# A change to a kernel

A Trainium2 kernel in Tile. Each change is traced through the code before it is run; then its result is given, and at the end why.

## The inputs

From the reference program:

~~~python
D_MODEL = 1024
BATCH = 1
SEQ = 1024
DEPTH = 1
MEM_LEN = 256
HEAD_DIM = 64
NSA_HEADS = 8
NSA_GROUPS = 2
NSA_HPG = NSA_HEADS // NSA_GROUPS
NSA_WIDTH = NSA_HEADS * HEAD_DIM
KV_WIDTH = NSA_GROUPS * HEAD_DIM
CMP_BLOCK = 32
CMP_STRIDE = 16
CMP_HIDDEN = 256
SLC_BLOCK = 64
SLC_TOPK = 16
WINDOW = 512
NSA_Q_BLOCK = 64
FORCE = 1e6
CONV_WIDTH = 512
CONV_KSIZE = 31
MEM_HEADS = 4
MEM_HEAD_DIM = 128
MEM_WIDTH = MEM_HEADS * MEM_HEAD_DIM
N_BRANCH = 3
D_FF = -(-8 * D_MODEL // (3 * 256)) * 256
IN_COLS = NSA_WIDTH + 6 * KV_WIDTH + 3 * NSA_HEADS + 2 * CONV_WIDTH + MEM_WIDTH + N_BRANCH * D_MODEL
RMS_EPS = 1e-6
LN_EPS = 1e-5
kernel_name = "nsa_conformer_memxattn_gated_hybrid"
_drawn_inputs = setup_inputs
def setup_inputs(seed: int = 0) -> dict:
    key = jax.random.key(seed)
    k = jax.random.split(key, 24)
    f32 = jnp.float32
    L = DEPTH
    def nrm(kk, shape, fan_in):
        return jax.random.normal(kk, shape, f32) * (fan_in ** -0.5)
    def gain(kk, shape):
        return 1.0 + 0.02 * jax.random.normal(kk, shape, f32)
    def small(kk, shape):
        return 0.01 * jax.random.normal(kk, shape, f32)
    return {
        "x": jax.random.normal(k[0], (BATCH, SEQ, D_MODEL), f32),
        "mem": jax.random.normal(k[1], (BATCH, MEM_LEN, D_MODEL), f32),
        "norm_mix": gain(k[2], (L, D_MODEL)),
        "w_in": nrm(k[3], (L, D_MODEL, IN_COLS), D_MODEL),
        "nsa_qk_norm": gain(k[4], (L, 4, HEAD_DIM)),
        "cmp_pos": 2.0 * small(k[5], (L, 2, CMP_BLOCK, HEAD_DIM)),
        "cmp_w1": nrm(k[6], (L, 2, CMP_BLOCK * HEAD_DIM, CMP_HIDDEN), CMP_BLOCK * HEAD_DIM),
        "cmp_w2": nrm(k[7], (L, 2, CMP_HIDDEN, HEAD_DIM), CMP_HIDDEN),
        "w_nsa_out": nrm(k[8], (L, NSA_WIDTH, D_MODEL), NSA_WIDTH),
        "conv_w": nrm(k[9], (L, CONV_KSIZE, 1, CONV_WIDTH), CONV_KSIZE),
        "conv_b": small(k[10], (L, CONV_WIDTH)),
        "conv_ln_g": gain(k[11], (L, CONV_WIDTH)),
        "conv_ln_b": small(k[12], (L, CONV_WIDTH)),
        "w_conv_out": nrm(k[13], (L, CONV_WIDTH, D_MODEL), CONV_WIDTH),
        "norm_mem": gain(k[14], (L, D_MODEL)),
        "w_mem_kv": nrm(k[15], (L, D_MODEL, 2 * MEM_WIDTH), D_MODEL),
        "mem_qk_norm": gain(k[16], (L, 2, MEM_HEAD_DIM)),
        "w_mem_out": nrm(k[17], (L, MEM_WIDTH, D_MODEL), MEM_WIDTH),
        "w_out": nrm(k[18], (L, D_MODEL, D_MODEL), D_MODEL),
        "norm_ffn": gain(k[19], (L, D_MODEL)),
        "w_gate": nrm(k[20], (L, D_MODEL, D_FF), D_MODEL),
        "w_up": nrm(k[21], (L, D_MODEL, D_FF), D_MODEL),
        "w_down": nrm(k[22], (L, D_FF, D_MODEL), D_FF),
    }
def setup_inputs(seed=0):
    import zlib
    import numpy as np
    out = dict(_drawn_inputs(seed))
    spreads = {}
    factors = {'norm_mix': 6.408,
     'nsa_qk_norm': 8.0,
     'cmp_pos': 31.723,
     'conv_b': 39.999,
     'conv_ln_g': 32.906,
     'conv_ln_b': 182.206,
     'norm_mem': 8.0,
     'mem_qk_norm': 8.0,
     'norm_ffn': 14.336}
    for name, (base, spread) in spreads.items():
        noise = np.random.default_rng([zlib.crc32(name.encode()), seed]).standard_normal(out[name].shape)
        drawn = base * np.exp(spread * noise) if base else spread * noise
        out[name] = __import__('jax').numpy.asarray(drawn.astype(out[name].dtype))
    for name, factor in factors.items():
        out[name] = (out[name] * factor).astype(out[name].dtype)
    return out
~~~

## The kernel

This version passes the check below. Parts that the changes do not touch are left out, as marked.

~~~python
from contextlib import ExitStack
import concourse.bass as bass
import concourse.tile as tile
from concourse import mybir
from concourse.masks import make_identity
from concourse._compat import with_exitstack
F32 = mybir.dt.float32
F32R = mybir.dt.float32r
BF16 = mybir.dt.bfloat16
AF = mybir.ActivationFunctionType
OP = mybir.AluOpType
AX = mybir.AxisListType
PSUM = bass.MemoryType.PSUM
DRAM = bass.MemoryType.DRAM
P = 128
S = 1024
D = 1024
NT = S // P
KT = D // P
FF = 2816
MEM = 256
NEG = -1.0e30
BIG = 3.0e38
RMS_EPS = 1e-6
LN_EPS = 1e-5
C_Q, C_KC, C_VC, C_KV, C_G, C_A, C_AG, C_QM, C_GM = 0, 512, 640, 768, 1280, 1304, 1816, 2328, 2840
TAPS = 31
FILL, TAP = 2000000, 1000000
ORDER = mybir.DependencyInfo(mybir.DependencyClass.NoSync, mybir.DependencyReason.DATA)
N_EARLY = 12
WB, SPREAD = 6, 84
TAP_LEAD = 12
N_MAIN, N_W, N_F = 16, 3, 2
@with_exitstack
def hybrid_layer_kernel(
    ctx: ExitStack, tc, x, mem, norm_mix, w_in, nsa_qk_norm, cmp_pos, cmp_w1, cmp_w2, w_nsa_out,
    conv_w, conv_b, conv_ln_g, conv_ln_b, w_conv_out, norm_mem, w_mem_kv, mem_qk_norm, w_mem_out,
    w_out, norm_ffn, w_gate, w_up, w_down, out,
):
    nc = tc.nc
    x, mem, out = x[0], mem[0], out[0]
    w_in, w_mem_kv, w_out = w_in[0], w_mem_kv[0], w_out[0]
    w_gate, w_up, w_down = w_gate[0], w_up[0], w_down[0]
    cp = ctx.enter_context(tc.tile_pool(name="consts", bufs=1))
    slabs = ctx.enter_context(tc.tile_pool(name="slabs", bufs=N_MAIN))
    wsp = ctx.enter_context(tc.tile_pool(name="wsp", bufs=N_W))
    wfp = ctx.enter_context(tc.tile_pool(name="wfp", bufs=N_F))
    stage = ctx.enter_context(tc.tile_pool(name="stage", bufs=2))
    t4p = ctx.enter_context(tc.tile_pool(name="t4p", bufs=4))
    t2p = ctx.enter_context(tc.tile_pool(name="t2p", bufs=6))
    fstp = ctx.enter_context(tc.tile_pool(name="fstp", bufs=1))
    fzp = ctx.enter_context(tc.tile_pool(name="fzp", bufs=2))
    smp = ctx.enter_context(tc.tile_pool(name="smp", bufs=12))
    cnt = [3, 2, 2]
    psp = [ctx.enter_context(tc.tile_pool(name=f"psp{i}", bufs=c, space=PSUM)) for i, c in enumerate(cnt)]
    pfp = ctx.enter_context(tc.tile_pool(name="pfp", bufs=8 - sum(cnt), space=PSUM))
    drp = ctx.enter_context(tc.tile_pool(name="drp", bufs=1, space=DRAM))
    count = [0]
    def nm(s):
        count[0] += 1
        return f"{s}_{count[0]}"
    def slab(shape, dt=F32R):
        return slabs.tile([P] + shape, dt, tag="slab", name=nm("slab"))
    def wslab(shape, dt=F32R):
        return wsp.tile([P] + shape, dt, tag="wsl", name=nm("wsl"))
    def fslab(shape, dt=F32R):
        return wfp.tile([P] + shape, dt, tag="fsl", name=nm("fsl"))
    turn = [0, 0, 0]
    def anyslab(shape, dt=F32R):
        turn[0] += 1
        return (fslab if turn[0] % 5 in (2, 4) else wslab)(shape, dt)
    def t4(shape, dt=F32):
        return t4p.tile([P] + shape, dt, tag="t4", name=nm("t4"))
    def t2(shape, dt=F32, p=P):
        return t2p.tile([p] + shape, dt, tag="t2", name=nm("t2"))
    def small(n):
        if n > 8:
            return smp.tile([P, n], F32, tag="smw", name=nm("smw"), bufs=3)
        return smp.tile([P, n], F32, tag="sm", name=nm("sm"))
    order = [i for j in range(max(cnt)) for i, c in enumerate(cnt) if j < c]
    def bank(shape, dt=F32, p=P, at=None):
        if at is None:
            turn[1] += 1
            at = order[turn[1] % len(order)]
        return psp[at].tile([p] + shape, dt, tag=f"ps{at}", name=nm("ps"))
    def fbank(shape, dt=F32, p=P):
        return pfp.tile([p] + shape, dt, tag="pf", name=nm("pf"))
    def anybank(shape, dt=F32, p=P):
        turn[2] += 1
        j = turn[2] % 8
        return fbank(shape, dt, p) if j == 7 else bank(shape, dt, p, order[j])
    def const(shape, dt, name, p=P):
        return cp.tile([p] + shape, dt, tag=name, name=name)
    class low:
        def __init__(self, by):
            self.by = by
        def __enter__(self):
            self.was = tc.cur_priority
            tc.cur_priority = self.was + self.by
        def __exit__(self, *a):
            tc.cur_priority = self.was
    def sub(eng, o, a, b):
        eng.tensor_tensor(o, a, b, op=OP.subtract)
    def split(hi, lo, src, eng=None):
        m = nc.scalar.copy(hi, src)
        return m, (eng or nc.vector).tensor_tensor(lo, src, hi.bitcast(F32), op=OP.subtract)
    roots = []
    def recip_rms(ss, n, eps, w):
        r = small(w)
        roots.append(nc.scalar.activation(r, ss, AF.Sqrt, scale=1.0 / n, bias=eps).ins)
        q = small(w)
        nc.vector.reciprocal(q, r)
        return q
    products = []
    def mm(o, a, b, start, stop):
        m = nc.tensor.matmul(o, a, b, start=start, stop=stop)
        n = 1
        for d in o.shape[1:]:
            n *= d
        products.append((m.ins, n if a.dtype == F32R else 4 * n))
        return m
    def mm3(o, ah, al, bh, bl, start, stop):
        first = mm(o, ah, bh, start, False)
        mm(o, ah, bl, False, False)
        mm(o, al, bh, False, stop)
        return first
    warm = small(1)
    nc.vector.memset(warm, 1.0)
    nc.scalar.activation(warm, warm, AF.Sqrt)
    eye = t2([P])
    make_identity(nc, eye)
    identr = const([P], F32R, "identr")
    nc.vector.tensor_copy(identr, eye)
    ident = identr.bitcast(F32)
    ones = const([P], F32, "ones")
    nc.vector.memset(ones, 1.0 / 512)
    strip = const([768], BF16, "strip")
    nc.gpsimd.memset(strip, 0.0)
    nc.gpsimd.affine_select(strip[:, :P], strip[:, :P], pattern=[[1, P]], base=0, channel_multiplier=-1,
                            compare_op=OP.is_gt, fill=NEG)
    nc.gpsimd.affine_select(strip[:, 640:], strip[:, 640:], pattern=[[-1, P]], base=0, channel_multiplier=1,
                            compare_op=OP.is_ge, fill=NEG)
    cmask = const([NT, 64], BF16, "cmask")
    nc.gpsimd.memset(cmask, 0.0)
    nc.gpsimd.affine_select(cmask, cmask, pattern=[[P, NT], [-16, 64]], base=-31, channel_multiplier=1,
                            compare_op=OP.is_ge, fill=NEG)
    rowok = const([1], F32, "rowok")
# ... lines 148 to 154 left out
    w2s = const([2, 2, 64], F32, "w2s")
    gsb = const([NT, 24], F32, "gsb")
    rqm = const([NT, 4], F32, "rqm")
    rqn = const([NT, 8], F32, "rqn")
    klast = const([2, P], F32R, "klast")
    vcmp = const([2, P], F32R, "vcmp")
    pd = drp.tile([2, 4, 2, 4, 32, 4, P], F32, tag="pd", name="pd")
    zd = drp.tile([3, KT, P, S], F32, tag="zd", name="zd")
    ud = drp.tile([4, P, S], F32, tag="ud", name="ud")
    od = drp.tile([4, P, S], F32, tag="od", name="od")
    md = drp.tile([4, P, 2, S], F32, tag="md", name="md")
    qraw = drp.tile([2, NT, P, 512], F32, tag="qraw", name="qraw")
    qt_m = drp.tile([NT, 4, 32, 4, P], F32, tag="qt_m", name="qt_m")
    qt_n = drp.tile([NT, 2, 2, 32, 4, P], F32, tag="qt_n", name="qt_n")
    gcol = const([2 * KT], F32, "gcol")
    def follow(m, i, why):
        tc.add_manual_dep(m.ins, i.name, ORDER, reason=why)
    his = []
    def norm_row(v, after=None):
        ss = small(1)
        m = nc.scalar.activation(t2([D], BF16), v, AF.Square, accum_out=ss)
        if after is not None:
            follow(m, after, "squares between casts")
        r = recip_rms(ss, D, RMS_EPS, 1)
        nc.vector.tensor_scalar(v, v, r, None, op0=OP.mult)
    def turn_pair(src, g0, dests, after=None):
        for kp in range(4):
            b = turned_pair([src[:, tt, :] for tt in range(2)], kp, after)
            hi, lo = dests(kp)
            for kk in range(2):
                g = gcol[:, g0 + 2 * kp + kk:g0 + 2 * kp + kk + 1]
                his.append(nc.scalar.activation(hi[:, kk], b[:, kk], AF.Copy, scale=g).ins)
                nc.vector.scalar_tensor_tensor(lo[:, kk], b[:, kk], g, hi[:, kk].bitcast(F32), op0=OP.mult,
                                               op1=OP.subtract)
    def turned_pair(js, kp, after=None):
        b = bank([2, 256])
        for kk in range(2):
            k = 2 * kp + kk
            for tt in range(2):
                m = nc.tensor.transpose(b[:, kk, tt * P:(tt + 1) * P], js[tt][:, k * P:(k + 1) * P], ident)
                if after is not None:
                    follow(m, after, "tiles by turns with products")
        return b
    XN = [[None] * 4 for _ in range(2)]
    def xn(hl, k, half, a=0, b=512):
        return XN[half][k // 2][:, hl, k % 2, a:b]
    def rows2(src, r0):
        xs = slab([2, D], F32)
        for tt in range(2):
            nc.sync.dma_start(xs[:, tt, :], src[r0 + tt * P:r0 + (tt + 1) * P, :])
        return xs
    def rows_x(tp):
        for tt in range(2):
            norm_row(xin[tp][:, tt, :], his[-1] if tp else None)
    def turn_x(tp):
        half, q = tp // 2, tp % 2
        if q == 0:
            for kp in range(4):
                XN[half][kp] = slab([2, 2, 512])
        turn_pair(xin[tp], 0, lambda kp: tuple(XN[half][kp][:, hl, :, q * 256:(q + 1) * 256] for hl in range(2)),
                  products[-1][0] if tp else None)
    def unit(src, shape, alloc=wslab, eng=None, load=False):
        if alloc is fslab:
            st = fstp.tile([P] + shape, F32, tag="fst", name=nm("fst"))
        else:
            st = stage.tile([P] + shape, F32, tag="st", name=nm("st"))
        ld = nc.sync.dma_start(st, src)
        w = alloc([2] + shape)
        split(w[:, 0], w[:, 1], st, eng)
        return (w, ld.ins) if load else w
    def col_unit(w, c0, n=P, alloc=wslab, eng=None, load=False):
        return unit(w[:, c0:c0 + n].rearrange("(k p) c -> p k c", p=P), [w.shape[0] // P, n], alloc, eng,
                    load)
    def row_units(w, c0, alloc=wslab, eng=None):
        return [unit(w[u * 512:(u + 1) * 512, c0:c0 + 256].rearrange("(k p) c -> p k c", p=P), [4, 256], alloc, eng)
                for u in range(2)]
    def chan_proj(w, half, act=xn, n=P, alloc=bank):
        o = alloc([512])
        for k in range(KT):
            mm3(o[:n], w[:, 0, k, :], w[:, 1, k, :], act(0, k, half), act(1, k, half), k == 0, k == KT - 1)
        return o
    def tok_proj(ws, tp, act=xn, alloc=bank, between=None):
        o = alloc([2, 256])
        for tt in range(2):
            if tt == 1 and between is not None:
                between()
            t = 2 * tp + tt
            half, a = t // 4, (t % 4) * P
            for k in range(KT):
                w = ws[k // 4]
                mm3(o[:, tt, :], act(0, k, half, a, a + P), act(1, k, half, a, a + P), w[:, 0, k % 4, :],
                    w[:, 1, k % 4, :], k == 0, k == KT - 1)
        return o
    def wide_unit(w, c0, u, alloc=wslab):
        st = stage.tile([P, 2, 512], F32, tag="st", name=nm("st"))
        nc.sync.dma_start(st, wide_rows(w, c0, u))
        if alloc is t4:
            w_ = (t4([2, 512], F32R), t4([2, 512], F32R))
        else:
            w_ = alloc([2, 2, 512])
            w_ = (w_[:, 0], w_[:, 1])
        split(w_[0], w_[1], st)
        return w_
    def wide_rows(w, c0, u):
        return w[u * 256:(u + 1) * 256, c0:c0 + 512].rearrange("(k p) c -> p k c", p=P)
    def wide_proj(ws, t):
        o = bank([512])
        half, a = t // 4, (t % 4) * P
        if t == 0 and len(products) == 0:
            for k0 in (0, 4):
                for hx, hw in ((0, 0), (1, 0), (0, 1)):
                    for k in range(k0, k0 + 4):
                        mm(o, xn(hx, k, half, a, a + P), ws[k // 2][hw][:, k % 2, :], k + hx + hw == 0,
                           k == KT - 1 and hw == 1)
            return o
        for k in range(KT):
# ... lines 271 to 273 left out
    def queries(ws, t, j, stat):
        h = stat.shape[2]
        ps = wide_proj(ws, t)
        raw, sq = t2([512]), t2([h, 512 // h])
        m = nc.scalar.copy(raw, ps)
        if j == 0:
            follow(m, roots[-1], "behind the next rows' roots")
        nc.sync.dma_start(qraw[j, t], raw)
        nc.scalar.activation(sq, ps.rearrange("p (h d) -> p h d", h=h), AF.Square)
        nc.vector.tensor_reduce(stat[:, t, :], sq, axis=AX.X, op=OP.add)
    def stat_rms(stat):
        nc.scalar.activation(stat, stat, AF.Sqrt, scale=stat.shape[2] / 512.0, bias=RMS_EPS)
        nc.vector.reciprocal(stat, stat)
# ... lines 287 to 303 left out
    def heads_norm(v, qn):
        a, h, d = v.shape[1:]
        sq = t2([a, h, d])
        nc.scalar.activation(sq, v, AF.Square)
        ss = small(a * h)
        nc.vector.tensor_reduce(ss, sq.rearrange("p a h d -> p (a h) d"), axis=AX.X, op=OP.add)
        r = recip_rms(ss, d, RMS_EPS, a * h)
        rb = r.rearrange("p (a h) -> p a h", a=a)[:, :, :, None].to_broadcast([P, a, h, d])
        nc.vector.tensor_tensor(qn, v, rb, op=OP.mult)
    def gain_mul(t, g):
        a, h, d = t.shape[1:]
        nc.vector.tensor_tensor(t, t, g[:, None, None, :].to_broadcast([P, a, h, d]), op=OP.mult)
# ... lines 316 to 320 left out
    nc.sync.dma_start(rows[KT:, :], norm_mem.rearrange("o (k p) -> (o k) p", p=P))
    b = bank([2 * KT])
    nc.tensor.transpose(b, rows, ident[:2 * KT, :2 * KT])
    nc.vector.tensor_copy(gcol, b)
# ... lines 325 to 339 left out
    rows_x(1)
    for t in range(NT):
        queries(ws, t, 0, rqm)
        if t % 2 == 0 and t < NT - 2:
            turn_x(t // 2 + 1)
            if t // 2 + 2 < 4:
# ... lines 346 to 353 left out
    nc.sync.dma_start(rows[TAPS + 2:TAPS + 3, :], conv_ln_b)
    b = bank([4, TAPS + 3])
    for ct in range(4):
        nc.tensor.transpose(b[:, ct, :], rows[:, ct * P:(ct + 1) * P], ident[:TAPS + 3, :TAPS + 3])
    nc.vector.tensor_copy(cw, b)
    prow = t2([2, P], p=16)
    nc.sync.dma_start(prow, cmp_pos[0].rearrange("s (m a) d -> m s (a d)", a=2))
    b = bank([2, 16])
    for s in range(2):
        nc.tensor.transpose(b[:, s, :], prow[:, s, :], ident[:16, :16])
# ... lines 364 to 366 left out
    def tap(ct, s):
        u, acc = U[ct][:, 0], U[ct][:, 1]
        if s == 0:
            return nc.vector.tensor_scalar(acc, u, cw[:, ct, 30:31], cw[:, ct, 31:32], op0=OP.mult, op1=OP.add)
        return nc.vector.scalar_tensor_tensor(acc[:, s:], u[:, :S - s], cw[:, ct, 30 - s:31 - s], acc[:, s:],
                                              op0=OP.mult, op1=OP.add)
# ... lines 373 to 387 left out
    st = stage.tile([P, KT, 24], F32, tag="st", name=nm("st"))
# ... lines 389 to 393 left out
    for half in range(2):
        c = slice(half * 512, (half + 1) * 512)
        ps = bank([512])
        for k in range(KT):
            for hl in range(2):
                mm(ps[:56], wg[:, k, 0:56], xn(hl, k, half), k == 0 and hl == 0, k == KT - 1 and hl == 1)
        nc.scalar.copy(gT[:24, c], ps[32:56])
        nc.vector.tensor_tensor(gT[:24, c], ps[:24], gT[:24, c], op=OP.add)
        nc.scalar.activation(gT[:24, c], gT[:24, c], AF.Sigmoid)
    b = bank([NT, 24])
    for t in range(NT):
        nc.tensor.transpose(b[:, t, :], gT[:24, t * P:(t + 1) * P], ident[:24, :24])
    nc.vector.tensor_copy(gsb, b)
    def compress_in(kind, c0):
        w = col_unit(w_in, c0)
        raw = t4([2, 512])
        for half in range(2):
            ps = chan_proj(w, half)
            for g in range(2):
                for par in range(2):
                    o = raw[par * 64:(par + 1) * 64, g, half * 256:(half + 1) * 256]
                    i = ps[g * 64:(g + 1) * 64, par::2]
                    nc.scalar.copy(o, i)
        rv = raw.rearrange("p g (i m) -> p m g i", m=8)
        AB = slab([2, 8, 2, 64], F32)
        A, B = AB[:, 0], AB[:, 1]
# ... lines 420 to 425 left out
    def compress(kind, A, B):
        ph = [bank([P]) for _ in range(2)]
        for q in range(2):
            w1 = wslab([8, 256], F32)
            nc.sync.dma_start(w1, cmp_w1[0, kind, q * 1024:(q + 1) * 1024, :].rearrange("(m p) j -> p m j", p=P))
            src = B if q else A
            for m in range(8):
                for j in range(2):
                    mm(ph[j], w1[:, m, j * P:(j + 1) * P], src[:, m], q == 0 and m == 0, q == 1 and m == 7)
        hT = t2([2, P])
        for j in range(2):
            nc.scalar.activation(hT[:, j, :], ph[j], AF.Gelu_apprx_tanh)
        return hT
    def compress_out(kind, hT, after=None):
        o = bank([64])
        for j in range(2):
            m = mm(o, hT[:, j, :], w2s[:, kind, j, :], j == 0, j == 1)
# ... lines 443 to 458 left out
    def turn_keys(cat, after):
        b = bank([P], F32R)
        follow(nc.tensor.transpose(b, cat.rearrange("p a d -> p (a d)"), identr), after, "turned behind products")
        nc.vector.tensor_copy(klast[:, :, 0:64], b.rearrange("p (g c) -> p g c", g=2).bitcast(F32))
# ... lines 463 to 470 left out
    MN = [slab([2, 4, 256]) for _ in range(2)]
    turn_pair(xs, KT, lambda kp: tuple(MN[kp // 2][:, hl, 2 * (kp % 2):2 * (kp % 2) + 2, :] for hl in range(2)))
    def mn(hl, k, half, a, b):
        return MN[k // 4][:, hl, k % 4, a:b]
    KM = slab([2, 4, 256])
    VM = slab([2, 2, 512])
    for hp in range(2):
        ps = tok_proj(row_units(w_mem_kv, hp * 256), 0, mn).rearrange("p t (h d) -> p t h d", h=2)
        if hp == 0:
            turn_keys(cat, products[-1][0])
            compress_out(1, hv, products[-1][0])
        kn = t2([2, 2, P])
        heads_norm(ps, kn)
        gain_mul(kn, gm[:, 1, :])
        b = bank([2, 256])
        for h in range(2):
            for tt in range(2):
                nc.tensor.transpose(b[:, h, tt * P:(tt + 1) * P], kn[:, tt, h, :], ident)
        split(KM[:, 0, 2 * hp:2 * hp + 2, :], KM[:, 1, 2 * hp:2 * hp + 2, :], b)
    for hp in range(2):
        ps = tok_proj(row_units(w_mem_kv, 512 + hp * 256), 0, mn)
        split(VM[:, 0, :, hp * 256:(hp + 1) * 256], VM[:, 1, :, hp * 256:(hp + 1) * 256], ps)
    msc, exps = float(P) ** -0.5, []
    def mem_qT(hp, tp):
        QM, raw = t4([2, 2, 2, 4, 32], F32R), t2([2, 4, 2, 32])
        for tt in range(2):
            nc.sync.dma_start(raw[:, tt],
                              qt_m[2 * tp + tt, :, :, :, 64 * hp:64 * hp + 64].rearrange("c r a (h s) -> (c r) a h s", h=2))
        for tt in range(2):
            split(QM[:, 0, tt], QM[:, 1, tt], raw[:, tt].rearrange("p a h s -> p h a s"), nc.gpsimd)
        return QM
    def mem_softmax(hp, tp, QM):
# ... lines 503 to 505 left out
        for tt in range(2):
            b = bank([2, 256])
            bs.append(b)
            for h in range(2):
# ... lines 510 to 525 left out
    def mem_squares(hp, tp, pm):
        T_ = t4([2, 4, 2, 2, 32])
        for tt in range(2):
            nc.vector.transpose(T_[:, :, :, :, tt, :].rearrange("p m c h s -> p h (m c) s"),
                                pm[:, tt].rearrange("p h (b s) -> p h b s", s=32))
        for a in range(4):
            nc.sync.dma_start(pd[hp, tp, :, :, :, a, :].rearrange("m c r x -> r (m c) x"),
                              T_[32 * a:32 * a + 32].rearrange("p m c h t s -> p (m c) (h t s)"))
    def mem_load(hp, tp):
        PT = slab([2, 2, 4, 2, 2, 32])
        nc.sync.dma_start(PT[:, 1].bitcast(F32).rearrange("p m a h t s -> p m (a h t s)"),
                          pd[hp, tp].rearrange("m c r a x -> (c r) m (a x)"))
        return PT
    def mem_out(hp, tp, PT):
        follow(split(PT[:, 0], PT[:, 1], PT[:, 1].bitcast(F32), nc.gpsimd)[0], exps[-1],
               "parts behind the next unit's exponentials")
        o = bank([2, 256])
        for h in range(2):
            hh = 2 * hp + h
# ... lines 545 to 550 left out
        for hl in range(2):
            nc.sync.dma_start(md[2 * hp:2 * hp + 2, :, hl, tp * 256:(tp + 1) * 256].rearrange("h p t -> p h t"),
                              om[hl].bitcast(F32))
    def mem_attention(ws):
        QM, PT = {0: mem_qT(0, 0)}, {}
# ... lines 556 to 573 left out
    KSW = [slab([2, S]) for _ in range(2)]
    nc.vector.tensor_copy(KSW[0][:, :, 0:64], klast[:, :, 0:64].bitcast(F32))
    def key_cols(s, t):
        if s == 1:
            return KSW[1][:, :, t * P:(t + 1) * P]
        return klast if t == NT - 1 else KSW[0][:, :, 64 + t * P:64 + (t + 1) * P]
    VSW = [slab([NT, 2, P]) for _ in range(2)]
    ws = [wide_unit(w_in, C_KV, u, alloc=t4 if u == 3 else wslab) for u in range(4)]
    def keys(t, cat):
        b = bank([2, 2, P], F32R)
        for j in range(4):
            nc.tensor.transpose(b[:, j // 2, j % 2, :], cat[:, j].rearrange("p a d -> p (a d)"), identr)
        for s in range(2):
            nc.vector.tensor_copy(key_cols(s, t), b[:, s].bitcast(F32))
    last = None
    for t in range(NT):
        if t < 4:
            square_queries(1, 4 + t, rqn)
# ... lines 592 to 603 left out
        last = cat
    keys(NT - 1, last)
    with low(TAP):
        along = products[first_tap:]
        total, run, j = sum(n for _, n in along), 0, 0
        for m, n in along:
            while j < len(taps) and run * (len(taps) + TAP_LEAD) >= j * total:
                tc.add_manual_dep(tap(*taps[j]).ins, m.name, ORDER, reason="taps along the projections")
# ... lines 612 to 615 left out
    def balanced(n):
        return [n] if n <= 4 else [n - n // 2, n // 2]
    def softmax_tail(i, g, br, h0, rec, tiles):
        for h in range(2):
            c0 = (4 * g + h0 + h) * 3 + br
            nc.gpsimd.tensor_scalar(tiles[h], tiles[h], rec[:, h:h + 1], gsb[:, i, c0:c0 + 1], op0=OP.mult, op1=OP.mult)
    QS, OB, QN, PC, WT, WP, WF, anchors, behind, tails = {}, {}, {}, {}, {}, {}, {}, [], [], []
    wd = drp.tile([2 * NT, 20, 32, 4, P], F32, tag="wd", name="wd")
    def chunks(i, br):
# ... lines 625 to 631 left out
        out, at = [(KSW[0], 0, 64, front)], front
        while at < min(i + 1, NT - 1):
            n = min(i + 1, NT - 1) - at
            out.append((KSW[0], 64 + at * P, 0, n))
            at += n
        if i == NT - 1:
            out.append((klast, 0, 0, 1))
        return out
    def load_q(i, g):
        QN[(i, g)] = t2([4, 4, 32])
        for u in range(2):
            nc.sync.dma_start(QN[(i, g)][64 * u:64 * u + 64].rearrange("p a h s -> p (a h s)"),
                              qt_n[i, g].rearrange("c r a x -> (c r) (a x)"))
    def turn_q(i, g):
        QT = stage.tile([P, 2, 4, 4, 32], F32R, tag="st", name=nm("qt"))
        split(QT[:, 0], QT[:, 1], QN[(i, g)].rearrange("p a h s -> p h a s"), nc.gpsimd)
        QS[(i, g)] = QT.rearrange("p l h a s -> p l h (a s)")
    def scores(i, g, br, hp):
        if br == 1 and hp == 0:
            pc = t2([4, 64])
            PC[(i, g)] = [pc[:, h, :] for h in range(4)]
        QT = QS[(i, g)]
# ... lines 654 to 663 left out
        for h in range(2):
            hh = 2 * hp + h
            o, last = 0, None
            for ci, (K, c0, lead, n) in enumerate(parts):
                w = lead + n * P
                b = bank([512], at=0)[:, :w]
                mm(b, QT[:, 0, hh, :], K[:, g, c0:c0 + w], True, False)
                mm(b, QT[:, 1, hh, :], K[:, g, c0:c0 + w], False, True)
# ... lines 672 to 689 left out
            exps.append(nc.scalar.activation(tiles[h], tiles[h], AF.Exp, scale=-1.0, bias=last,
                                             accum_out=den[:, h:h + 1]).ins)
            if h == 0 and tails:
                tails.pop()(peak.ins)
        todo = list(behind)
# ... lines 695 to 697 left out
        def tail(after):
            n = 4 if br == 1 else 2
            follow(nc.vector.reciprocal(rec[:, :n], den[:, :n]), after, "reciprocals behind the next maxima")
            if br == 1:
                if i == 0:
                    nc.vector.tensor_scalar(rec[:, 2:4], rec[:, 2:4], rowok, None, op0=OP.mult)
                softmax_tail(i, g, 0, 2 * hp, rec[:, 2:4], short[2 * hp:2 * hp + 2])
            softmax_tail(i, g, br, 2 * hp, rec[:, 0:2], tiles)
            if br == 2:
                behind.append(lambda after: turn_window(i, g, hp, nb, pt, after))
        tails.append(tail)
        return tiles
    def turn_window(i, g, hp, nb, pt, after):
        full = min(nb, 4)
        if hp == 0:
            WT[(i, g)] = [(wslab([16, 4, 32], F32)[:, :4 * full], 0, full)]
            if nb > 4:
                t5 = pt[:, 2 * nb * P:2 * nb * P + 512].rearrange("p (n h q) -> p n h q", h=4, q=32)
                WT[(i, g)].append((t5, 4, 1))
        both = pt[:, :2 * nb * P].rearrange("p (h n k) -> p n h k", h=2, k=32)
        for T_, j0, n in WT[(i, g)]:
            follow(nc.vector.transpose(T_[:, :, 2 * hp:2 * hp + 2, :], both[:, 4 * j0:4 * (j0 + n)]), after,
                   "turned behind the next maxima")
        if hp == 1:
            behind.append(lambda after: square_store(i, g, after))
    def square_store(i, g, after):
        for T_, j0, n in WT[(i, g)]:
            for a in range(4):
                follow(nc.sync.dma_start(
                    wd[2 * i + g, 4 * j0:4 * (j0 + n), :, a, :].rearrange("n k q -> k n q"),
                    T_[32 * a:32 * a + 32].rearrange("p n h q -> p n (h q)")), after, "stores behind the next maxima")
    def window_load(i, g):
        full = min(i + 1, 4)
        WT[(i, g)] = slab([4, 4, 4, 32])
        for j0 in range(0, full, 2):
            square_load(WT[(i, g)][:, j0:min(j0 + 2, full)], i, g, j0)
    def square_load(o, i, g, j0):
        n = o.shape[1]
        nc.sync.dma_start(o.bitcast(F32).rearrange("p j a h q -> p j (a h q)"),
                          wd[2 * i + g, 4 * j0:4 * (j0 + n)].rearrange("(j b) k a q -> (b k) j (a q)", b=4))
    def window_parts(i, g, j0):
        nb = min(i + 1, 5)
        if j0 >= nb:
            return
        if j0 == 0 and nb > 4:
            WF[(i, g)] = t4([2, 4, 4, 32], F32R)
            square_load(WF[(i, g)][:, 0:1], i, g, 4)
        n = min(2, nb - j0)
        if j0 == 4:
            lo, hi = WF[(i, g)][:, 0:1], WF[(i, g)][:, 1:2]
        else:
            lo, hi = WT[(i, g)][:, j0:j0 + n], t4([2, 4, 4, 32], F32R)[:, :n]
        follow(split(hi, lo, lo.bitcast(F32), nc.gpsimd)[0], exps[-1], "parts behind the last exponential")
        WP[(i, g, j0)] = (hi, lo)
    def window_products(i, g, j0):
        nb, k0 = min(i + 1, 5), max(0, i - 4)
        if j0 >= nb:
            return
        o = OB[(i, g)].rearrange("p h (a q) -> p h a q", a=4)
        for j in range(min(2, nb - j0)):
            for hl, t_ in enumerate(WP[(i, g, j0)]):
                m = mm(o, VSW[1][:, k0 + j0 + j, g, :], t_[:, j].rearrange("p a h q -> p h a q"),
                       False, j0 + j == nb - 1 and hl == 1)
        if j0 < 4:
            anchors.append((WB + nb, m.ins))
    def heads_out(i, g):
        o = OB[(i, g)]
        bot = t2([4, P], p=64)
        nc.scalar.copy(bot, o[64:128])
        nc.vector.tensor_tensor(bot, o[0:64], bot, op=OP.add)
        put = lambda: follow(
            nc.sync.dma_start(od[2 * g:2 * g + 2, :, i * P:(i + 1) * P].rearrange("c (h d) t -> d (c h) t", d=64), bot),
            exps[-1], "stored behind the last exponential")
        due.setdefault(4 * (2 * i + g) + 10, []).insert(0, put)
    def values(u, tiles):
        i, g, br, hp = u
        if br == 0:
            OB[(i, g)] = bank([4, P], at=2)
        o = OB[(i, g)]
        if br == 0:
            b = bank([4, P], at=1)
            for h in range(4):
                nc.tensor.transpose(b[:64, h, :], tiles[h], ident)
            pt = t2([4, P], F32R)
            split(pt[:64], pt[64:], b[:64])
            m = mm(o.rearrange("p h q -> p (h q)"), vcmp[:, g, :], pt.rearrange("p h q -> p (h q)"), True, False)
            anchors.append((3, m.ins))
            return
        nb = i + 1
        oh = o[:, 2 * hp:2 * hp + 2, :].rearrange("p h q -> p (h q)")
        for j0 in range(0, nb, 2):
            js = range(j0, min(j0 + 2, nb))
            b = bank([2, 2, P], at=1)
            pt = t4([2, 2, 2 * P], F32R)
            for j in js:
                for h in range(2):
                    nc.tensor.transpose(b[:, j - j0, h, :], tiles[h][:, j * P:(j + 1) * P], ident)
            n = len(js)
            bv = b.rearrange("p j h q -> p j (h q)")
            split(pt[:, 0, :n], pt[:, 1, :n], bv[:, :n])
            for j in js:
                for hl in range(2):
                    m = mm(oh, VSW[0][:, j, g, :], pt[:, hl, j - j0, :], False, False)
        anchors.append((WB + nb, m.ins))
    load_q(0, 0)
    turn_q(0, 0)
    due = {}
    for n in range(2 * NT):
        i, g = n // 2, n % 2
        for at, br, hp in ((0, 2, 0), (1, 2, 1), (2, 1, 0), (3, 1, 1)):
            step = 4 * n + at
            for f_ in due.pop(step, []):
                f_()
            if (br, hp) == (2, 1) and n + 1 < 2 * NT:
                load_q((n + 1) // 2, (n + 1) % 2)
            if (br, hp) == (1, 0) and n + 1 < 2 * NT:
                turn_q((n + 1) // 2, (n + 1) % 2)
            tiles = scores(i, g, br, hp)
            if br == 2 and hp == 0:
                for late, what, j0 in ((7, window_parts, 0), (8, window_parts, 2), (8, window_products, 0),
                                       (9, window_parts, 4), (9, window_products, 2), (9, window_products, 4)):
                    due.setdefault(step + late, []).append(lambda f=what, i=i, g=g, j0=j0: f(i, g, j0))
                due[step + 9].append(lambda i=i, g=g: heads_out(i, g))
            if br == 2:
                continue
            if hp == 0:
                due.setdefault(step + 4, []).append(lambda i=i, g=g: window_load(i, g))
                due[step + 4].append(lambda u=(i, g, 0, 0): values(u, PC[u[:2]]))
            due.setdefault(step + 4, []).append(lambda u=(i, g, br, hp), tiles=tiles: values(u, tiles))
    tails.pop()(exps[-1])
    while due:
        for f_ in due.pop(min(due)):
            f_()
    late = (3 * KT - N_EARLY) * 2 * KT
    total = sum(w_ for w_, _ in anchors)
    spread, run = [], 0
    for w_, ins in anchors:
        run += w_
        while len(spread) < min(late, late * run * 100 // (total * SPREAD)):
            spread.append(ins)
    with low(FILL):
        for n_ in range(3 * KT):
            b_, d_ = (2, 0, 1)[n_ // KT], n_ % KT
            w = col_unit(w_in, C_GM + b_ * D + d_ * P, alloc=fslab,
                         eng=nc.vector if n_ < N_EARLY else nc.gpsimd)
            for h_ in range(2):
                ps = (bank if n_ > 20 and h_ else fbank)([512])
                for k in range(KT):
                    first = mm3(ps, w[:, 0, k, :], w[:, 1, k, :], xn(0, k, h_), xn(1, k, h_), k == 0, k == KT - 1)
                    j = ((n_ - N_EARLY) * 2 + h_) * KT + k
                    if j >= 0:
                        tc.add_manual_dep(first.ins, spread[j].name, ORDER, reason="spread over the attention")
                z = fzp.tile([P, 512], F32, tag="fz", name=nm("fz"))
                nc.scalar.copy(z, ps)
                nc.scalar.dma_start(zd[b_, d_, :, h_ * 512:(h_ + 1) * 512], z)
    def layer_norm(units):
        U = [slab([2, S], F32) for _ in range(4)]
        for ct in range(4):
            nc.sync.dma_start(U[ct][:, 1], ud[ct])
        def sum4(part):
            for a, b_ in ((0, 1), (2, 3), (0, 2)):
                i0 = U[a][:, part] if (a, b_) != (0, 2) else U[0][:, 0]
                i1 = U[b_][:, part] if (a, b_) != (0, 2) else U[2][:, 0]
                nc.vector.tensor_tensor(U[a][:, 0], i0, i1, op=OP.add)
                yield
        halves = [slice(half * 512, (half + 1) * 512) for half in range(2)]
        yield from sum4(1)
        for c in halves:
            yield
            pm_ = bank([512])
            after = products[-1][0]
            follow(mm(pm_, ones, U[0][:, 0, c], True, True), after, "means behind the last products")
            for ct in range(4):
                nc.vector.tensor_tensor(U[ct][:, 1, c], U[ct][:, 1, c], pm_, op=OP.subtract)
                if ct % 2:
                    yield
        for ct in range(4):
            nc.scalar.activation(U[ct][:, 0], U[ct][:, 1], AF.Square)
        yield from sum4(0)
        for c in halves:
            yield
            pv = bank([512])
            after = products[-1][0]
            follow(mm(pv, ones, U[0][:, 0, c], True, True), after, "means behind the last products")
            rs = t2([512])
            nc.scalar.activation(rs, pv, AF.Sqrt, scale=1.0, bias=LN_EPS)
            nc.vector.reciprocal(rs, rs)
            yield
            for ct in range(4):
                nc.vector.tensor_tensor(U[ct][:, 1, c], U[ct][:, 1, c], rs, op=OP.mult)
                if ct % 2:
                    yield
        for ct in range(4):
            nc.scalar.activation(U[ct][:, 0], U[ct][:, 1], AF.Silu, scale=cw[:, ct, 32:33], bias=cw[:, ct, 33:34])
            w = slab([2, S])
            split(w[:, 0], w[:, 1], U[ct][:, 0])
            units.append(w)
            yield
    acc = [slab([2, S], F32) for _ in range(4)]
    MG = [[None] * 4 for _ in range(2)]
    branches = ((2, w_mem_out), (0, w_nsa_out), (1, w_conv_out))
    nxt, conv = [slab([2, S]) for k in range(4)], []
    for k in range(4):
        nc.sync.dma_start(nxt[k].bitcast(F32), md[k])
    steps = layer_norm(conv)
    for n_, (br, wt) in enumerate(branches):
        ins = nxt
        for dp in range(4):
            w = unit(wt[0, :, dp * 256:(dp + 1) * 256].rearrange("(k p) c -> p k c", p=P), [4, 256], alloc=anyslab)
            if dp == 2 and n_ == 0:
                nxt = [unit(od[k], [S], alloc=slab) for k in range(4)]
            elif n_ == 1:
                nxt = conv
            for d_ in (2 * dp, 2 * dp + 1):
                for _ in range(n_ + 1):
                    next(steps, None)
                wc = (d_ % 2) * P
                zz = t4([S])
                nc.sync.dma_start(zz, zd[br, d_])
                follow(nc.scalar.activation(zz, zz, AF.Sigmoid), exps[-1], "behind the last exponential")
                for half in range(2):
                    z = zz[:, half * 512:(half + 1) * 512]
                    ps = (anybank if n_ or dp < 2 and half else bank)([512])
                    for k in range(4):
                        i_ = ins[k]
                        mm3(ps, w[:, 0, k, wc:wc + P], w[:, 1, k, wc:wc + P],
                            i_[:, 0, half * 512:(half + 1) * 512], i_[:, 1, half * 512:(half + 1) * 512],
                            k == 0, k == 3)
                    a = acc[dp][:, d_ % 2, half * 512:(half + 1) * 512]
                    if n_ == 0:
                        nc.vector.tensor_tensor(a, ps, z, op=OP.mult)
                    else:
                        nc.vector.tensor_tensor(z, ps, z, op=OP.mult)
                        nc.gpsimd.tensor_tensor(a, a, z, op=OP.add)
                    if n_ == 2:
                        if d_ % 2 == 0:
                            MG[half][dp] = slab([2, 2, 512])
                        m = MG[half][dp]
                        split(m[:, 0, d_ % 2, :], m[:, 1, d_ % 2, :], a)
    def mg(hl, k, half, a, b):
        return MG[half][k // 2][:, hl, k % 2, a:b]
    hd = drp.tile([4, P, 2, D], F32, tag="hd", name="hd")
    FH = FF // P // 2
    ad = drp.tile([FF // P, P, S], F32, tag="ad", name="ad")
    ads = drp.tile([4, FH, P, 512], F32, tag="ads", name="ads")
    def emit_act(f, half, a):
        nc.sync.dma_start(ad[f][:, half * 512:(half + 1) * 512], a)
    def left_low(f, a0, a1):
        s_ = t2([512])
        sub(nc.gpsimd, s_, a0, a1)
        nc.sync.dma_start(ads[2, f], s_)
    def left_high(f, a0, a1):
        k = f - FH
        s_ = slab([4, 512], F32)
        nc.sync.dma_start(s_[:, 0], ad[k][:, 512:])
        nc.sync.dma_start(s_[:, 1], ad[k][:, :512])
        nc.gpsimd.tensor_tensor(s_[:, 0], a1, s_[:, 0], op=OP.add)
        sub(nc.gpsimd, s_[:, 1], s_[:, 0], s_[:, 1])
        sub(nc.gpsimd, s_[:, 2], a0, s_[:, 1])
        nc.sync.dma_start(ads[0, k], s_[:, 0])
        nc.sync.dma_start(ads[1, k], s_[:, 1])
        nc.sync.dma_start(ads[3, k], s_[:, 2])
    def gate_up(f):
        return [col_unit(w, f * P, alloc=anyslab) for w in (w_gate, w_up)]
    def plain(f, half, w):
        pg = chan_proj(w[0], half, alloc=anybank)
        s_ = t2([512])
        nc.scalar.activation(s_, pg, AF.Silu)
        pu = chan_proj(w[1], half, alloc=anybank)
        nc.vector.tensor_tensor(s_, pu, s_, op=OP.mult)
        emit_act(f, half, s_)
        return s_
    T = [[None] * 2 for _ in range(4)]
    raw, held, last = [None, None], [[], []], []
    def sb_fz():
        return fzp.tile([P, 2, 256], F32, tag="fz", name=nm("fz"))
    js = [[None] * 2 for _ in range(4)]
    def scale_h(t):
        ss = small(1)
        nc.vector.tensor_tensor(ss, sq2[t][:, 0:1], sq2[t][:, 1:2], op=OP.add)
        r = recip_rms(ss, D, RMS_EPS, 1)
        js[t // 2][t % 2] = t4([D])
        nc.vector.scalar_tensor_tensor(js[t // 2][t % 2], H[t // 2][:, t % 2, :], r, gff, op0=OP.mult, op1=OP.mult)
    def norm_h(tp):
        half, q = tp % 2, tp // 2
        c = slice(q * 256, (q + 1) * 256)
        if q == 0:
            for kp in range(4):
                XN[half][kp] = slab([2, 2, 512])
        at = []
        def turned(kp):
            b = turned_pair(js[tp], kp)
            at.append(split(XN[half][kp][:, 0, :, c], XN[half][kp][:, 1, :, c], b))
            return b
        def keep(n, j, v, c=c):
            if T[n][j] is None:
                T[n][j] = slab([2, 2, 512])
            two = split(T[n][j][:, 0, :, c], T[n][j][:, 1, :, c], v)
            if last:
                for pair_ in last:
                    for m, behind in zip(two, pair_):
                        tc.add_manual_dep(m.ins, behind.ins.name, ORDER, reason="sums' parts behind the rows'")
        if half == 0:
            raw[0], raw[1] = [sb_fz() for _ in range(2)], t4([2, 2, 256])
            for kp in range(4):
                nc.scalar.copy(raw[0][kp] if kp < 2 else raw[1][:, kp - 2], turned(kp))
            return
        if q == 1:
            rows = [turned(kp) for kp in range(4)]
            last.extend(at)
            for f_ in held[0]:
                f_()
            held[0].clear()
        for j in range(2):
            r0, r1 = (rows[j], rows[j + 2]) if q == 1 else (turned(j), turned(j + 2))
            l0, l1 = raw[0][j], raw[1][:, j]
            d0, d1, d2 = (t2([2, 256]) for _ in range(3))
            sub(nc.vector, d0, r0, l0)
            sub(nc.vector, d1, r1, d0)
# ... lines 1017 to 1027 left out
    H = [None] * 4
    gff = fstp.tile([P, D], F32, tag="fst", name="gff")
    nc.sync.dma_start(gff, norm_ffn.to_broadcast([P, D]))
    sq2 = [small(2) for _ in range(NT)]
    def out_units(c, allocs):
        return [unit(w_out[u * 256:(u + 1) * 256, c * 512:(c + 1) * 512].rearrange("(k p) c -> p k c", p=P), [2, 512],
                     alloc=allocs[u]) for u in range(4)]
    nxt = out_units(0, [anyslab] * 4)
    for c in range(2):
        cs = slice(c * 512, (c + 1) * 512)
        ws = nxt
        if c == 1:
            w0 = [col_unit(w_gate, 0)]
        for t in range(NT):
            tp, tt = t // 2, t % 2
            half, a = t // 4, (t % 4) * P
            if c == 0 and tt == 0:
                H[tp] = slab([2, D], F32)
            if c == 0:
                xr = t2([512])
                nc.sync.dma_start(xr, x[t * P:(t + 1) * P, cs])
            else:
                if tt == 0:
                    xp = stage.tile([P, 2, 512], F32, tag="st", name=nm("st"))
                    nc.sync.dma_start(xp, x[t * P:(t + 2) * P, cs].rearrange("(a p) c -> p a c", p=P))
                xr = xp[:, tt]
            ps = anybank([512])
            for k in range(KT):
                w = ws[k // 2]
                mm3(ps, mg(0, k, half, a, a + P), mg(1, k, half, a, a + P), w[:, 0, k % 2, :], w[:, 1, k % 2, :],
                    k == 0, k == KT - 1)
            h = H[tp][:, tt, cs]
            nc.vector.tensor_tensor(h, ps, xr, op=OP.add)
            nc.scalar.activation(xr, h, AF.Square, accum_out=sq2[t][:, c:c + 1])
            if c == 1:
                if t == NT - 1:
                    w0.append(col_unit(w_up, 0, eng=nc.gpsimd))
                scale_h(t)
# ... lines 1066 to 1069 left out
        if c == 0:
            nxt = out_units(1, [wslab, lambda s_: fslab(s_), wslab, lambda s_: fslab(s_)])
    a0 = plain(0, 0, w0)
    norm_h(3)
    left_low(0, a0, plain(0, 1, w0))
    def pieces(f):
        st = []
        for w in (w_gate, w_up):
            r = stage.tile([P, 2, 4, P], F32, tag="st", name=nm("st"))
# ... lines 1079 to 1087 left out
        if f % 2 == 0:
            A, S12, S34 = (wslab([2, 2, 4, P]) for _ in range(3))
            U = fstp.tile([P, 2, 4, P], F32R, tag="fst", name=nm("u2"))
            U = (U[:, 0], U[:, 1])
        else:
            A, S12, S34 = (al([2, 2, 4, P]) for al in (fslab, fslab, slab))
            U = tuple(fzp.tile([P, 4, P], F32R, tag="fz", name=nm("u2")) for _ in range(2))
# ... lines 1095 to 1099 left out
    def product(w, o):
        ps = anybank([512])
        for k in range(4):
            mm3(ps, w(0, k), w(1, k), o(0, k), o(1, k), k == 0, k == 3)
        return ps
    def seven(f, A, S12, S34, U):
        def wt(t, n_):
            return lambda hl, k: t[:, hl, n_, k, :]
        def xb(half, u):
            return lambda hl, k: xn(hl, 4 * u + k, half)
        def ts(n_):
            return lambda hl, k: T[n_][k // 2][:, hl, k % 2, :]
        def plus(o, a_, b_):
            nc.vector.tensor_tensor(o, a_, b_, op=OP.add)
# ... lines 1114 to 1131 left out
    for f in range(1, FF // P):
        nxt = pieces(f + 1) if f + 1 < FF // P else None
        seven(f, *w)
        w = nxt
    cols = [slice(0, 512), slice(512, 1024)]
    chain = [slab([2, 2, 512], F32) for _ in range((FH + 1) // 2)]
    pools = ([0, 0, 0, 2], [1, 1, 2, None])
    X, Y = [[fbank([512]) if i is None else bank([512], at=i) for i in at] for at in pools]
    H = [slab([2, D], F32) for _ in range(4)]
    def ch(k):
        return chain[k // 2][:, k % 2]
    def src2():
        turn[0] += 1
        if turn[0] % 3:
            return t4([2, 512])
        return stage.tile([P, 2, 512], F32, tag="st", name=nm("st"))
    def wq(k, kh, dh):
        f = kh * FH + k
        return w_down[f * P:(f + 1) * P, cols[dh]]
    def aq(k, th, kh):
        return ad[kh * FH + k][:, cols[th]]
    def pair(dst, left, right):
        nc.sync.dma_start(dst[:, 0], left)
        nc.sync.dma_start(dst[:, 1], right)
        return dst
    def one(src):
        r = t2([512])
        nc.sync.dma_start(r, src)
        return r
    def p1(k):
        if k in (3, 5, 7, 9):
            tp = (k - 3) // 2
            nc.sync.dma_start(H[tp], hd[tp])
        return pair(src2(), aq(k, 0, 0), wq(k, 0, 0))
    def p5(k):
        c = pair(ch(k), ads[0, k], wq(k, 0, 1))
        sub(nc.vector, c[:, 1], c[:, 1], one(wq(k, 0, 0)))
        return c
    def p6(k):
        c = ch(k)
        nc.sync.dma_start(c[:, 0], ads[1, k])
        sub(nc.vector, c[:, 1], one(wq(k, 1, 1)), c[:, 1])
        return c
    def p3(k):
        return pair(src2(), ads[3, k], wq(k, 1, 1))
    def p7(k):
        c = pair(src2(), ads[2, k], wq(k, 1, 1))
        sub(nc.vector, c[:, 1], c[:, 1], one(wq(k, 0, 1)))
        return c
    def p2(k):
        return pair(src2(), aq(k, 0, 1), wq(k, 1, 0))
    def p4(k):
        c = pair(src2(), aq(k, 1, 1), wq(k, 1, 0))
        sub(nc.vector, c[:, 1], c[:, 1], ch(k)[:, 1])
        return c
    def product(B, srcs, start, last=False):
        def operand(k):
            s_ = srcs(k)
            o = anyslab([2, 2, 512])
            split(o[:, 0], o[:, 1], s_)
            return o
        def run(k, t, o):
            r = slice(t * P, (t + 1) * P)
            ah, al, bh, bl = o[:, 0, 0, r], o[:, 1, 0, r], o[:, 0, 1], o[:, 1, 1]
            for j, (a_, b_) in enumerate(((ah, bh), (ah, bl), (al, bh))):
                nc.tensor.matmul(B[t], a_, b_, start=start and k == 0 and j == 0, stop=k == FH - 1 and j == 2,
                                 skip_group_check=True)
        n_last = 4 if last else 0
# ... lines 1200 to 1208 left out
    def into(B, th, dh, final):
        for t in range(4):
            tp = 2 * (t // 2) + th
            h = H[tp][:, t % 2, cols[dh]]
            nc.vector.tensor_tensor(h, B[t], h, op=OP.add)
            if final:
                r0 = tp * 256 + t % 2 * P
                nc.sync.dma_start(out[r0:r0 + P, cols[dh]], h)
# ... lines 1217 to 1230 left out
_INS = ["x", "mem", "norm_mix", "w_in", "nsa_qk_norm", "cmp_pos", "cmp_w1", "cmp_w2", "w_nsa_out", "conv_w", "conv_b",
        "conv_ln_g", "conv_ln_b", "w_conv_out", "norm_mem", "w_mem_kv", "mem_qk_norm", "w_mem_out", "w_out",
        "norm_ffn", "w_gate", "w_up", "w_down"]
_OUTS = [((1, 1024, 1024), "float32")]
def kernel(**inputs):
# ... lines 1236 to 1242 left out
    for name in _INS:
        a = _np.ascontiguousarray(inputs[name])
        arrays[f"in_{name}_dram"] = a
        args.append(nc.dram_tensor(f"in_{name}_dram", a.shape, _mybir.dt.from_np(a.dtype), kind="ExternalInput").ap())
    for i, (shape, dtype) in enumerate(_OUTS):
        dt = _mybir.dt.from_np(_np.dtype(dtype))
        args.append(nc.dram_tensor(f"out_{i}_dram", shape, dt, kind="ExternalOutput").ap())
# ... lines 1250 to 1254 left out
~~~

## The check

Each version is built for the chip and then run in the instruction-level simulator with its race detector on. The run must end, and the outputs must be finite and agree with the reference within bounds. A version can fail by a data race, a semaphore race, a deadlock, NaN or inf, wrong values, a read of memory that it has not written, or a refusal by the build. The simulator fills memory that was never written with NaN and refuses most reads of bytes that still belong to an earlier tile. Tile gives a tile its slot at its first write; tiles of one tag take their slots in the order in which the code first writes them, while other ready work may be reordered; a deadlock over slots is found when the kernel is built.

## Change 1, to the kernel above

~~~diff
--- before.py
+++ after.py
@@ -28,7 +28,7 @@
 FILL, TAP = 2000000, 1000000
 ORDER = mybir.DependencyInfo(mybir.DependencyClass.NoSync, mybir.DependencyReason.DATA)
 N_EARLY = 12
-WB, SPREAD = 6, 84
+WB, SPREAD = 6, 82
 TAP_LEAD = 12
 N_MAIN, N_W, N_F = 16, 3, 2
 @with_exitstack
@@ -812,6 +812,10 @@
                 load_q((n + 1) // 2, (n + 1) % 2)
             if (br, hp) == (1, 0) and n + 1 < 2 * NT:
                 turn_q((n + 1) // 2, (n + 1) % 2)
+            if step == 4 * (2 * NT - 1) + 1:
+                mem_in = [slab([2, S]) for k in range(4)]
+                for k in range(4):
+                    nc.sync.dma_start(mem_in[k].bitcast(F32), md[k])
             tiles = scores(i, g, br, hp)
             if br == 2 and hp == 0:
                 for late, what, j0 in ((7, window_parts, 0), (8, window_parts, 2), (8, window_products, 0),
@@ -896,9 +900,7 @@
     acc = [slab([2, S], F32) for _ in range(4)]
     MG = [[None] * 4 for _ in range(2)]
     branches = ((2, w_mem_out), (0, w_nsa_out), (1, w_conv_out))
-    nxt, conv = [slab([2, S]) for k in range(4)], []
-    for k in range(4):
-        nc.sync.dma_start(nxt[k].bitcast(F32), md[k])
+    nxt, conv = mem_in, []
     steps = layer_norm(conv)
     for n_, (br, wt) in enumerate(branches):
         ins = nxt
~~~

### Trace

1. Hunks in order.
- `SPREAD` 84 -> 82: alters only how `spread` maps low-priority fill products to `anchors` (NoSync edges).
- At `step == 61`, after that step's `due` calls and before `scores`: four F32R `slab([2, S])` tiles (8 KiB per partition, pool `slabs`, 16 slots), each written by a sync DMA from `md[k]`.
- After the fill: the old allocation and loads go; `nxt = mem_in`.

2. Does `spread` stay long enough? `late` = (24-12)*2*8 = 192, and the largest `j` is ((23-12)*2+1)*8+7 = 191. At the last anchor, run*100/(total*82) exceeds 1, so the list reaches 192. Every edge points to an earlier attention product, so the edges alone close no circle.

3. Are `md`, the name and the dtype sound? `mem_in` is bound once at n = 15, before `nxt = mem_in`. The `md` stores belong to `mem_out`. The call of `mem_attention` is left out, but its definition precedes `KSW`. Tile tracks the DRAM tile, and the DMA has the form of the old one. The removed block carried no explicit wait.

4. Which slabs are held at step 61? `XN` has 8, read by the fill to its end. `KSW` has 2 and `VSW` has 2. That is 12, leaving 4. `window_load` for n runs at 4n+6 and `window_products` ends at 4n+9. WT of n = 13 is therefore last read in the calls of step 61, just before the new lines, and returns its slot. WT of n = 14 is written at step 62.

5. Do the score tiles use the 4 remaining slots? Their allocation in `scores` is left out, so sizes must bound it. A selected pair at i = 7 spans 2*1024 fp32 = 8 KiB. A window `pt` with nb = 5 spans 1280+512 columns = 7 KiB. A `t4` tile has 4 KiB, a `t2` 2 KiB, and `stage` holds QT and projection staging. `fsl` serves the fill. Tiles this large fit the `slab` or `wsl` tags. Selected pairs live four steps (two at once), window pairs add two and the `wslab` of `turn_window` adds one. That makes five against 3 `wsl` slots, so some score tiles plausibly sit in `slab`.

6. Case: selected pairs in `slab`, window pairs in `wsl` (2+1 = 3 fits exactly). At step 61 the n = 14 pairs from steps 58 and 59 are live until `values` at 62 and 63. Free slabs: 16-12-2 = 2, for `mem_in[0]` and `mem_in[1]`. `KSW[1]`, apparently the window keys beside `VSW[1]`, returns after the scores of 61 and serves `mem_in[2]`. The pair freed by `values` at 62 serves `mem_in[3]`. WT of n = 14 then needs the pair freed by `values` at 63. In `due[63]`, `window_parts(14, j0=0)` was appended at step 56 and `values` at 59, so the `hi` t4 of `window_parts` is first written before the t4 `pt` of `values`. That `hi` reads WT of n = 14. The circle is WT -> `values(63)` -> t4 order -> `window_parts` -> WT.

7. Can another slot break it? `KSW[0]` is read by the scores of 62 and 63, whose selected slabs come after WT in tag order. `XN` waits for the fill. Anchor weights sum to 666 and 82% is 546. The run is 549 at the step 60 product, so the anchors alone would let the fill finish. Yet for `n_ > 20` and h_ = 1 it takes `bank`, whose tags serve attention's banks first, and the last `fsl` weights wait on those units. `XN` stays held.

8. Other case: window pairs in `slab`, selected pairs in `wsl`. `pt` of step 60 is live, so 3 are free. `mem_in[3]` needs `KSW[1]` or that `pt`. The scores of 61 have two heads times `balanced(5)` = [3, 2], four banks against 3 of tag ps0. Emptying a bank apparently writes the new `pt`, which comes after `mem_in[3]`. The old `pt` (its fifth block `t5`) is released by `square_store`, which needs the second pair. This also closes a circle.

9. After attention: `mem_in` 4, `U` 4, `acc` 4 and `od` units 4 make 16, as before the move, once XN is free. That part closes.

10. Weighing: data, names, dtype and spread length hold. The `mem_in` tiles stay held to the merge products, while attention still needs slabs at steps 61 to 63. Both plausible placements of the score tiles end in a slot cycle that the build would find. The hidden allocation in `scores` is the uncertainty. The forecast is a deadlock.

Verdict before the run: it deadlocks (chance of passing: 35 in 100).

### Result

The version deadlocked.

~~~text
DeadlockException: Deadlock detected!
Tile st_1453_8139 (needed by I-8140, InstDMACopy from kernel.py::221) is waiting for a slot of tag 'st' of pool 'stage' (bufs=2); all of that tag's slots are held by qt_1169_6015, st_1441_8062.
Tile ps_1244_6320 (needed by I-6321, InstMatmult from kernel.py::116) is waiting for a slot of tag 'ps0' of pool 'psp0' (bufs=3); all of that tag's slots are held by ps_1241_6302, ps_1242_6308, ps_1243_6312.
Tile slab_1224_6236 (needed by I-6237, InstDMACopy from kernel.py::736) is waiting for a slot of tag 'slab' of pool 'slabs' (bufs=16); all of that tag's slots are held by slab_1191_6107, slab_1211_6199, slab_1212_6200, slab_1213_6201, slab_1214_6202, slab_23_196, slab_24_197, slab_25_198, slab_26_199, slab_397_2694, slab_399_2697, slab_400_2698, slab_62_403, slab_63_404, slab_64_405, slab_65_406.
Tile wsl_1442_8064 (needed by I-8065, InstTensorCopy from kernel.py::105) is waiting for a slot of tag 'wsl' of pool 'wsp' (bufs=3); all of that tag's slots are held by wsl_1202_6161, wsl_1215_6207, wsl_1223_6232.
Tile ps_1253_6366 (needed by I-6368, InstMatmult from kernel.py::794) is waiting for a slot of tag 'ps1' of pool 'psp1' (bufs=2); all of that tag's slots are held by ps_1249_6342, ps_1251_6354.
Tile gff_9025 (needed by I-9026, InstDMACopy from kernel.py::1032) is waiting for a slot of tag 'fst' of pool 'fstp' (bufs=1); all of that tag's slots are held by fst_1431_7997.
Tile fsl_1432_7999 (needed by I-8000, InstTensorCopy from kernel.py::105) is waiting for a slot of tag 'fsl' of pool 'wfp' (bufs=2); all of that tag's slots are held by fsl_1420_7877, fsl_1426_7938.
If the tiles on a line above must be live at the same time, raise bufs= for their tag or give some of them another tag.
  line 1252, in kernel: with _tile.TileContext(nc, schedule_with_timeline_sim=True) as tc:
~~~

## Trying a fix

Trace step 6 found it: `slab_1211` to `slab_1214` are `mem_in`; `slab_1224` is WT of n = 14, refused at line 736; `slab_1191` is likely the step 59 pair; `ps_1253` is stuck in `values`. The four loads must follow the last pair written by `scores`.

~~~diff
--- before.py
+++ after.py
@@ -813,8 +813,4 @@
             if (br, hp) == (1, 0) and n + 1 < 2 * NT:
                 turn_q((n + 1) // 2, (n + 1) % 2)
-            if step == 4 * (2 * NT - 1) + 1:
-                mem_in = [slab([2, S]) for k in range(4)]
-                for k in range(4):
-                    nc.sync.dma_start(mem_in[k].bitcast(F32), md[k])
             tiles = scores(i, g, br, hp)
             if br == 2 and hp == 0:
@@ -830,4 +826,7 @@
             due.setdefault(step + 4, []).append(lambda u=(i, g, br, hp), tiles=tiles: values(u, tiles))
     tails.pop()(exps[-1])
+    mem_in = [slab([2, S]) for k in range(4)]
+    for k in range(4):
+        nc.sync.dma_start(mem_in[k].bitcast(F32), md[k])
     while due:
         for f_ in due.pop(min(due)):
~~~

After step 63, `XN`, `VSW`, WT of n = 14 and two pairs likely hold 13 slabs. Three serve `mem_in`; the fourth follows `window_products` at 65. WT of n = 15 then takes the pair freed by `values` at 66, which precedes `window_parts` at 67. No circle shows. The risks are this thin margin, the hidden allocation in `scores` and `SPREAD` at 82. A pass is likely. Chance of passing: 82 in 100.

The patched version passed the check.

The run confirms that step 61 was too early for the loads, and that `SPREAD` at 82 and the fill's `bank` are harmless once the loads come later. The patch cures the fault for the check (it was not run on a chip) and gives up prefetching during the last scores. "The four loads must follow" is too strong: `ps = (bank if n_ > 20 and h_ else fbank)([512])` shows another place, where `XN` could be freed. The forecast's count guessed at the left-out allocation in `scores`.

## Why change 1 failed

The deciding rule, first writes of a tag in code order, is the checker's stated rule. It closes the circle of step 6 only while `XN` stays held, as step 7 adds. `XN` frees its slots only when the fill ends. For `n_ > 20 and h_` the fill takes `bank`, so its banks queue behind those of the attention. The attention waits for a slab, the slabs for the fill, and the fill for those banks.

Before the change the same `bank` line was harmless, because the `md` slabs were requested after the attention. The patched version keeps that line and `SPREAD` at 82, so neither deadlocks without the early `mem_in`. Its loads come after the last `scores` call, so no score tile queues behind them.

On a chip. The build stops while the instructions are being ordered, so no program exists and nothing reaches a chip.

The trace in hindsight. Steps 6 and 7 decided it together, and both hold: the slot circle of step 6 needed `XN` held, and step 7 says why it was: `bank`, "whose tags serve attention's banks first". Steps 5, 6 and 8 rested on the left-out tile allocation in `scores`. The holder list fits step 6, and step 8's alternative is unlikely. The t4 order in step 6 follows from the printed `due` lists, but the message names no t4 tile. It names no bank of the fill either: that the fill waits there is inferred from the `bank` line and from `fsl_1432`, which waits while `fsl_1420` and `fsl_1426` hold both slots. The patched version leaves the fill as it was and takes `mem_in` out of the tag order ahead of the window slab of step 62 and the score slabs of steps 62 and 63.

To carry over. When tiles are allocated earlier out of a full tag, list what must be released for the next request, and check whether the releasing work, even low-priority work written later, itself needs a slot of a tag queued behind the blocked code.
